# A change to a kernel

A Trainium2 kernel in raw Bass. Each change is traced through the code before it is run; then its result is given, and at the end why.

## The inputs

From the reference program:

~~~python
D_MODEL = 1024
BATCH = 1
SEQ = 512
DEPTH = 2
N_BRANCHES = 4
BRANCH_WIDTH = D_MODEL // 2
D_FF = 2816
ROPE_THETA = 10000.0
NORM_EPS = 1e-6
M2_HEAD_DIM = 64
M2_HEADS = BRANCH_WIDTH // M2_HEAD_DIM
M2_GROUPS = 2
M2_STATE = 64
M2_CONV = 4
M2_CHUNK = 128
M2_CONV_DIM = BRANCH_WIDTH + 2 * M2_GROUPS * M2_STATE
M2_IN = BRANCH_WIDTH + M2_CONV_DIM + M2_HEADS
S5_GROUP = 16
S5_GROUPS = BRANCH_WIDTH // S5_GROUP
S5_STATE = 64
S5_IN = BRANCH_WIDTH
DSA_HEAD_DIM = 64
DSA_HEADS = BRANCH_WIDTH // DSA_HEAD_DIM
DSA_IDX_HEADS = 4
DSA_IDX_DIM = 64
DSA_TOPK = 256
DSA_QBLOCK = 128
DSA_IN = 3 * BRANCH_WIDTH + DSA_IDX_HEADS * DSA_IDX_DIM + DSA_IDX_DIM + DSA_IDX_HEADS
HG_HEADS = 4
HG_KDIM = 128
HG_VDIM = BRANCH_WIDTH // HG_HEADS
HG_CHUNK = 32
HG_IN = 2 * HG_HEADS * HG_KDIM + 2 * BRANCH_WIDTH
D_IN = M2_IN + S5_IN + DSA_IN + HG_IN
IN_SPLITS = [M2_IN, M2_IN + S5_IN, M2_IN + S5_IN + DSA_IN]
kernel_name = "hybrid_gated_ssd_s5_dsa_hgrn2_macaron"
~~~

The reference program's inputs, by name, type and shape:

~~~text
x: float32 [1, 512, 1024]
positions: int32 [1, 512]
ffn1_norm: float32 [2, 1024]
ffn1_w1: float32 [2, 1024, 2816]
ffn1_w3: float32 [2, 1024, 2816]
ffn1_w2: float32 [2, 2816, 1024]
mix_norm: float32 [2, 1024]
w_in: float32 [2, 1024, 5708]
w_gate: float32 [2, 1024, 4096]
w_branch: float32 [2, 4, 512, 1024]
w_out: float32 [2, 1024, 1024]
m2_conv_w: float32 [2, 4, 768]
m2_conv_b: float32 [2, 768]
m2_dt_bias: float32 [2, 8]
m2_a_log: float32 [2, 8]
m2_d: float32 [2, 8]
m2_norm: float32 [2, 512]
s5_lam_re: float32 [2, 32, 64]
s5_lam_im: float32 [2, 32, 64]
s5_b_re: float32 [2, 32, 64, 16]
s5_b_im: float32 [2, 32, 64, 16]
s5_c_re: float32 [2, 32, 16, 64]
s5_c_im: float32 [2, 32, 16, 64]
s5_d: float32 [2, 512]
s5_log_dt: float32 [2, 32]
s5_w_glu: float32 [2, 512, 1024]
dsa_q_norm: float32 [2, 64]
dsa_k_norm: float32 [2, 64]
hg_gamma: float32 [2, 512]
hg_norm: float32 [2, 512]
ffn2_norm: float32 [2, 1024]
ffn2_w1: float32 [2, 1024, 2816]
ffn2_w3: float32 [2, 1024, 2816]
ffn2_w2: float32 [2, 2816, 1024]
~~~

## The kernel

This version passes the check below. Parts that the changes do not touch are left out, as marked.

~~~python
import math
import numpy as np
import concourse.bass as bass
from concourse import mybir
from contextlib import ExitStack
DEPTH, SEQ, DM, DFF = 2, 512, 1024, 2816
BW = DM // 2
P = 128
KT = DM // P
NB = SEQ // P
BT = BW // P
EPS = 1e-6
# ... lines 13 to 17 left out
S5_POW = 2 * S5_Q + 1
# ... lines 19 to 25 left out
FF_TILES = DFF // P
THIRDS = [8, 8, 6]
FFN_LOTS = 2 * FF_TILES + KT * len(THIRDS)
ORDER = (1, 2, 0, 3)
TURN = {g: i for i, g in enumerate(ORDER)}
# ... lines 31 to 106 left out
        elif step[0] in ("glu", "out"):
            lots.append(step)
        elif step[0] in ("gate", "branch"):
            lots.append((step[0] + str(step[1]), step[2]))
    return lots
MIX = mix_lots()
MIX_LOTS = len(MIX)
NLOT = 2 * FFN_LOTS + MIX_LOTS
MIX0, FFN2_0 = FFN_LOTS, FFN_LOTS + MIX_LOTS
def outputs_of(kind):
    return 2 if kind == "glu" or kind.startswith("branch") else 1
OUT0 = [0]
# ... lines 119 to 129 left out
LOT_AT = {MIX[_i]: MIX0 + _i for _i in range(MIX_LOTS)}
def out_at(kind, i, half=0):
    return OUT0[LOT_AT[(kind, i)]] + half
PAR_SIZES = dict(ffn1_norm=8, mix_norm=8, ffn2_norm=8, conv_w=24, conv_b=6, dt_bias=8, a_log=8, m2_d=4,
                 m2_norm=4, lam_re=16, lam_im=16, log_dt=16, s5_d=4, q_norm=1, k_norm=1, hg_norm=4)
PAR_AT, NPAR = {}, 0
# ... lines 136 to 148 left out
X_AT, H_AT, RING_AT = 0, 8, 24
MERGED_AT, YHL_AT, ARENA_AT = 48, 56, 64
CON_OFF = 97 * TILE + 96
def trunk(nc, x_in, positions, w_lots, par_in, s5_in, con_in, gamma_in, out, s5_taps):
    f32, f32r, i32, u32 = mybir.dt.float32, mybir.dt.float32r, mybir.dt.int32, mybir.dt.uint32
    ALU, ACT, AX = mybir.AluOpType, mybir.ActivationFunctionType, mybir.AxisListType
    MUL, ADD, SUB = ALU.mult, ALU.add, ALU.subtract
    AFT = ACT
    ctx = ExitStack()
    with ctx:
        def at(name, shape, dt, tile, byte=0):
            return nc.alloc_sbuf_tensor_at(name, shape, dt, offset=BASE + tile * TILE + byte)
        BASE = -(-nc.sbuf_base // 32) * 32
        x = at("x", [P, KT, SEQ], f32, X_AT)
        h_hi = at("h_hi", [P, KT, SEQ], f32r, H_AT)
        h_lo = at("h_lo", [P, KT, SEQ], f32r, H_AT + 8)
        raw = at("raw", [P, 4, 8, P], f32, RING_AT)
        w_hi = at("w_hi", [P, 4, 8, P], f32r, RING_AT + 8)
        w_lo = at("w_lo", [P, 4, 8, P], f32r, RING_AT + 16)
        merged = at("merged", [P, KT, SEQ], f32, MERGED_AT)
# ... lines 169 to 172 left out
        par = at("par", [P, NPAR], f32, 0, par_off)
# ... lines 174 to 177 left out
        epsc, warm = eps_warm[:, 0:1], eps_warm[:, 1:2]
# ... lines 179 to 187 left out
        def PC(name, i):
            return PR(name, i, i + 1)
        ident, ones = C("ident"), C("upper", P, 2 * P)
# ... lines 191 to 194 left out
        A, M, Y = ARENA_AT, MERGED_AT, YHL_AT
        g_hi = at("g_hi", [P, 8, SEQ], f32r, M)
        g_lo = at("g_lo", [P, 8, SEQ], f32r, Y)
        silu_a = at("silu_a", [P, 2, SEQ], f32, A)
        gated = at("gated", [P, 2, SEQ], f32, A + 2)
# ... lines 200 to 205 stand in the diff
        s5_ca = at("s5_ca", [P, 2, 16, S5_Q + 1, 16], f32, A + 4)
        s5_pre = at("s5_pre", [P, 2, 16, P], f32, A + 13)
        s5_cos = at("s5_cos", [P, S5_TILES, S5_CH], f32, A + 21)
# ... lines 209 to 216 stand in the diff
        s5_bb = at("s5_bb", [P, 2, 16, 16], f32, 0, extra + 6 * TILE)
        s5_tap = at("s5_tap", [P, 4, 2 * P], f32, 0, extra)
        s5_s = at("s5_s", [P, 2, S5_TILES, S5_CH + 1], f32, 0, extra)
        s5_v = at("s5_v", [P, 32, 4, 16], f32, A)
# ... lines 221 to 272 left out
        gtmp = at("gtmp", [P, 6, DEPTH, 4], f32, ARENA_AT + 22)
        o_nat = at("o_nat", [P, NB, DM], f32, ARENA_AT)
# ... lines 275 to 281 stand in the diff
            gel_done glu_y_done y_hi_done y_done small_psum small_done merge_used  da_sq da_ms
            da_rms da_qn da_rot da_rot_done da_rel da_relu da_score da_logit da_max da_exp da_prob
# ... lines 284 to 288 left out
        for name in LAYER:
            sems[name] = ctx.enter_context(nc.semaphore(name))
        for name in """go_sp go_act go_dve go_pe c_con c_rest c_freq c_x0 c_x1 c_x2 c_x3 c_pos c_gam p_x p_xt p_ang p_trig p_gam1 p_gam2 p_seq
                e_x e_o e_out""".split():
            sems[name] = ctx.enter_context(nc.semaphore(name))
        S = sems
        first, last = sems[LAYER[0]].num, sems["layer_end"].num
        assert last - first == len(LAYER) - 1
        raw_in = [S["raw_in%d" % i] for i in range(4)]
        free = [S["free%d" % i] for i in range(4)]
        block = ctx.enter_context(nc.Block())
        def wait_out(eng, t):
            eng.wait_ge(S["out_done"], t + 1)
        def wait_taken(eng, t):
            t0, it = t if isinstance(t, tuple) else (t, 0)
            if isinstance(t, tuple) or t >= 0:
                eng.wait_ge(free[t0 % 4], it + (t0 // 4 + 1))
        def end_of_layer(eng, go):
            eng.drain()
            eng.sem_inc(S["layer_end"], 1)
            eng.wait_ge(go, 1)
            eng.sem_clear(go)
        def split_hi(act, n0, it=0):
            if isinstance(it, int) and n0 >= NLOT:
                return
            s = n0 % 4
            act.wait_ge(raw_in[s], 16 * (it + n0 // 4 + 1))
            if n0 >= 4:
                act.wait_ge(S["out_done"], USED_AT[n0 - 4] + 4 * it)
            act.activation(w_hi[:, s], raw[:, s], AFT.Copy).then_inc(S["hi_done"], 1)
        def split_lo(eng, n0, it=0):
            if isinstance(it, int) and n0 >= NLOT:
                return
# ... lines 322 to 327 stand in the diff
            y = s5_y2[:, :, P * f:P * (f + 1)].rearrange("p t (j e o) -> p e j t o", e=2, o=16)
            return y[:, e]
        class Order:
            def __init__(self, eng, sem):
                self.eng, self.sem, self.n = eng, sem, 0
            def do(self, ins):
                self.n += 1
                ins.then_inc(self.sem, 1)
                return self.n
# ... lines 337 to 339 left out
        def _(pe):
            def gemm(n0, it, xh, xl, nk, k0=0, t0=None, ready=None):
                s, t0 = n0 % 4, OUT0[n0] if t0 is None else t0
                begin(n0, it, t0)
                for k in range(nk):
                    if ready is not None:
                        pe.wait_ge(S[ready[0]], ready[1] + k + 1)
                    m = passes(bank[t0 % 4], s, k0 + k, xh, xl, k, nk)
                m.then_inc(S["out_done"], 1)
            def begin(n0, it, t0):
                pe.wait_ge(S["lo_done"], it * 4 + (n0 + 1))
                if t0 >= 4:
                    pe.wait_ge(free[t0 % 4], it + t0 // 4)
            def passes(b, s, kw, xh, xl, k, nk):
# ... lines 354 to 366 stand in the diff
                s, w = n0 % 4, P * lots
                pe.wait_ge(S["lo_done"], n0 + lots)
                per = NB // lots
                for b in range(NB):
                    t = OUT0[n0] + b // per
                    if b % per == 0:
                        pe.wait_ge(free[t % 4], t // 4)
# ... lines 374 to 376 left out
                    for k in range(KT):
                        pe.matmul(o, h_hi[:, k, tok], wh[:, :, k], start=(k == 0), stop=False)
                        pe.matmul(o, h_lo[:, k, tok], wh[:, :, k], start=False, stop=False)
                        m = pe.matmul(o, h_hi[:, k, tok], wl[:, :, k], start=False, stop=(k == KT - 1))
                    if b % per == per - 1:
# ... lines 382 to 403 stand in the diff
                        for j in range(4):
                            gemm(n + j, it, g_hi, g_lo, J, ready=("g_done", g0 - J) if j == 0 else None)
# ... lines 406 to 408 left out
            def s5_taps_of():
                pe.wait_ge(S["s5_ca_ready"], 1)
                for st in range(S5_TILES):
                    q, jt = st % 4, st // 4
                    for c in range(2):
# ... lines 414 to 426 stand in the diff
                for s4 in range(4):
# ... lines 428 to 434 stand in the diff
                        pe.matmul(o, xh[:, s4], w_hi[:, :, k], start=(k == 0), stop=False)
                        pe.matmul(o, xl[:, s4], w_hi[:, :, k], start=False, stop=False)
# ... lines 437 to 446 stand in the diff
                pass
            def glu(i):
                n = LOT_AT[("glu", i)]
                for half in range(2):
                    gemm(n, 0, gel_hi, gel_lo, BT, k0=4 * half, t0=OUT0[n] + half,
                         ready=("gel_done", 0) if i == half == 0 else None)
            def turn_small():
                wait_taken(pe, out_at("small", 0))
# ... lines 455 to 461 left out
            def branch(g, pair):
                n, ready = LOT_AT[("branch%d" % g, pair)], None
                if pair == 0:
                    ready = ("y_done", BT * TURN[g])
                    if g == 2:
                        pe.wait_ge(S["y_done"], BT * (TURN[g] + 1))
                for half in range(2):
                    gemm(n, 0, y_hi, y_lo, BT, k0=BT * half, t0=OUT0[n] + half, ready=None if half else ready)
# ... lines 470 to 475 stand in the diff
                    for i in range(4):
                        m = pe.transpose(bank[S5_W_BANK[j]][:, P * i:P * (i + 1)], s5_pre[:, j // 4, 4 * (j % 4) + i],
                                         ident)
                    m.then_inc(S["s5_w_psum"], 1)
            def s5_turn():
                for s4 in range(4):
                    wait_taken(pe, out_at("u", s4))
# ... lines 483 to 571 left out
            def turn(u, e):
# ... lines 573 to 756 left out
            for b in range(NB):
                pe.wait_ge(S["c_x%d" % b], 16)
                for i in range(KT):
                    m = pe.transpose(bank[i][:, P * b:P * (b + 1)], x_nat[:, b, P * i:P * (i + 1)], ident)
                    if b == NB - 1:
                        m.then_inc(S["p_x"], 1)
# ... lines 763 to 769 stand in the diff
                end_of_layer(pe, S["go_pe"])
            for b in range(NB):
# ... lines 772 to 777 left out
        def _(sp):
            first_cols, freq = CON_AT["blk"], CON_AT["invfreq"]
            sp.dma_start(pos_i[:, :], positions.partition_broadcast(P)).then_inc(S["c_pos"], 16)
            sp.dma_start(con[:, freq:NCON], con_in[:, freq:NCON]).then_inc(S["c_freq"], 16)
            sp.dma_start(gam[:, :, :], gamma_in).then_inc(S["c_gam"], 16)
# ... lines 783 to 794 stand in the diff
                sp.dma_start(s5_bc[:, :, :, :].rearrange("p a b c -> p (a b c)"), s5_in[layer, :, 0:1024]) \
                  .then_inc(S["s5_in"], 16)
                sp.dma_start(s5_bp[:, :, :, :].rearrange("p a b c -> p (a b c)"), s5_in[layer, :, 1024:2048]) \
                  .then_inc(S["s5_in"], 16)
                def ring(first, to):
                    with sp.Fori(first, to) as it:
                        for s in range(4):
                            sp.wait_ge(S["lo_done"], it * 4 + (s - 3))
                            sp.dma_start(raw[:, s].rearrange("p k m -> p (k m)"),
                                         w_lots[layer * NLOT + it * 4 + s]).then_inc(raw_in[s], 16)
                ring(1, MIX0 // 4)
                sp.wait_ge(S["s5_tap_d"], 4)
                taps = s5_taps.rearrange("i (j g) c -> g i j c", g=8)
                for g in range(8):
                    sp.dma_start(taps[g], s5_tap[16 * g:16 * g + 16]).then_inc(S["s5_tap_out"], 16)
                ring(MIX0 // 4, MIX0 // 4 + 1)
                sp.wait_ge(S["s5_tap_out"], 16 * 8)
                sp.wait_ge(S["out_done"], OUT0[MIX0])
# ... lines 813 to 823 stand in the diff
                sp.wait_ge(S["e_o"], 2 * (b + 1))
                sp.dma_start(out[P * b:P * (b + 1), :], o_nat[:, b]).then_inc(S["e_out"], 16)
            sp.wait_ge(S["e_out"], 16 * NB)
        @block.gpsimd
        def _(pool):
            def after(kind, i):
                split_lo(pool, LOT_AT[(kind, i)] + 4)
            seq = Order(pool, S["pool_seq"])
# ... lines 832 to 838 left out
            def s5_matrices():
# ... lines 840 to 843 left out
                pool.tensor_tensor(s5_mag[:, :, :], s5_k[:, 12].unsqueeze(2).broadcast_to(wide),
                                   C("cnz").unsqueeze(1).broadcast_to(wide), MUL).then_inc(S["s5_mag_ready"], 1)
# ... lines 846 to 856 left out
                pool.sem_inc(S["s5_ca_ready"], 1)
# ... lines 858 to 866 left out
            def mixing():
                pool.wait_ge(S["lo_done"], MIX0 + 4)
                for step in SCRIPT:
# ... lines 870 to 876 left out
                            after(step[1], i)
                    elif step[0] in ("glu", "out"):
# ... lines 879 to 889 stand in the diff
        def _(act):
# ... lines 891 to 937 stand in the diff
                                split_hi(act, n + j + 4, it)
                        if which == 0:
                            s5_prepare(2 * th + 1)
                    n += KT
            def s5_prepare(phase):
                pw = lambda i: s5_pw[:, i].rearrange("p a b -> p (a b)")
                if phase == 0:
                    act.wait_ge(S["par_in"], 16)
                    act.activation(s5_k[:, 0], PR("log_dt"), AFT.Exp).then_inc(S["s5_step"], 1)
                elif phase == 1:
                    act.wait_ge(S["s5_args"], 1)
                    act.activation(pw(0), pw(0), AFT.Exp).then_inc(S["s5_powers"], 1)
                    act.activation(s5_k[:, 12], s5_k[:, 11], AFT.Exp).then_inc(S["s5_powers"], 1)
                    chain(act.activation(pw(2), pw(1), AFT.Abs))
                    act.activation(pw(3), pw(1), AFT.Sin, scale=2 * PI).then_inc(S["s5_powers"], 1)
                    act.activation(pw(2), pw(2), AFT.Sin, scale=-2 * PI, bias=half_pi[:, :]).then_inc(S["s5_powers"], 1)
                elif phase == 2:
                    act.wait_ge(S["s5_phase"], 1)
                    chain(act.activation(s5_cos[:, :, :], s5_sin[:, :, :], AFT.Abs))
                    act.activation(s5_sin[:, :, :], s5_sin[:, :, :], AFT.Sin, scale=2 * PI).then_inc(S["s5_rot"], 1)
# ... lines 958 to 964 left out
            def evac(dst, n, func=AFT.Copy, **kw):
# ... lines 966 to 968 left out
                act.activation(dst, src, func, **kw).then_inc(free[t % 4], 1)
# ... lines 970 to 974 left out
            def pair(kind, i):
                n, dst = LOT_AT[(kind, i)], da_v if kind == "v" else hv
                for half in range(2):
# ... lines 978 to 980 left out
                    act.activation(dst[:, 2 * half:2 * half + 2, P * i:P * (i + 2)], src, AFT.Copy) \
                       .then_inc(free[t % 4], 1)
                split_hi(act, n + 4)
                split_hi(act, n + 5)
            def lot(kind, i):
                n = LOT_AT[(kind, i)]
                if kind == "small":
                    t = OUT0[n]
                    wait_out(act, t)
                    act.activation(small_t[0:12, :], bank[t % 4][0:12, :], AFT.Copy).then_inc(free[t % 4], 1)
# ... lines 991 to 1011 left out
                elif kind == "hg":
                    evac(hg[:, i], n, AFT.Tanh, scale=0.5)
# ... lines 1014 to 1025 stand in the diff
                act.activation(small[:, :, :], src, AFT.Copy).then_inc(S["small_done"], 1)
            def gate(g, i):
                n = LOT_AT[("gate%d" % g, i)]
# ... lines 1029 to 1032 left out
                act.activation(gate_th[:, i % 2], bank[t % 4][:, :], AFT.Tanh, scale=0.5).then_inc(free[t % 4], 1)
                split_hi(act, n + 4)
            def branch(g, pair):
                split_hi(act, LOT_AT[("branch%d" % g, pair)] + 4)
            def merge(g, pair):
# ... lines 1038 to 1050 stand in the diff
                    act.activation(s5_w[:, j // 4, 4 * (j % 4):4 * (j % 4) + 4].rearrange("p a b -> p (a b)"),
                                   bank[S5_W_BANK[j]][:, :], AFT.Copy).then_inc(S["s5_w_done"], 1)
# ... lines 1053 to 1059 left out
            def s5_out(phase):
                if phase:
                    for f in range(2):
                        act.wait_ge(S["s5_y"], f + 1)
                        act.activation(y_columns(f, 0), y_bank(f, 0), AFT.Copy).then_inc(S["s5_y2_act"], 1)
            def s5_back():
                pass
            def s5_end():
                for i in range(4):
# ... lines 1069 to 1076 left out
                    act.activation(gel_hi[:, i], gel[:, i % 2], AFT.Copy).then_inc(S["gel_hi_done"], 1)
            def glu(i):
# ... lines 1079 to 1083 left out
                act.activation(glu_th[:, i % 2], bank[t % 4][:, :], AFT.Tanh, scale=0.5).then_inc(free[t % 4], 1)
# ... lines 1085 to 1116 left out
            def exps(u):
                hp, b = UNITS[u]
                w = P * (b + 1)
                for v in (2 * u, 2 * u + 1):
                    act.wait_ge(S["da_max"], v + 1)
                    act.activation(da_p[:, v % 4, 0:w], da_p[:, v % 4, 0:w], AFT.Exp, scale=0.125,
                                   bias=da_st[:, v, 1:2], accum_out=da_st[:, v, 2:3]).then_inc(S["da_exp"], 1)
# ... lines 1124 to 1212 left out
            def hg_gates(h, phase):
# ... lines 1214 to 1223 left out
                else:
# ... lines 1225 to 1229 left out
                    act.activation(X[3], X[3], AFT.Exp).then_inc(S["hg_el"], 1)
            def hg_head(h, phase):
# ... lines 1232 to 1235 left out
                elif phase == 2:
                    act.wait_ge(S["hg_op"], h + 1)
                    for j in range(NB):
                        act.activation(he[:, h % 2, 3, P * j:P * (j + 1)], bank[5][:, P * j:P * (j + 1)], AFT.Square,
                                       scale=P ** -0.5, accum_out=hst[:, h % 2, 0, j:j + 1]).then_inc(S["hg_sq"], 1)
                    act.wait_ge(S["hg_sq"], NB * (h + 1))
                    chain(act.activation(hst[:, h % 2, 1], hst[:, h % 2, 0], AFT.Ln, bias=epsc[:, :]))
                    act.activation(hst[:, h % 2, 1], hst[:, h % 2, 1], AFT.Exp, scale=-0.5).then_inc(S["hg_rms"], 1)
# ... lines 1244 to 1261 left out
            act.wait_ge(S["p_ang"], 2)
            act.activation(rope_sin[:, :], ang[:, 0], AFT.Sin).then_inc(S["p_trig"], 1)
# ... lines 1264 to 1288 stand in the diff
                    act.wait_ge(S["e_x"], 2 * b + half + 1)
                    act.activation(o_nat[:, b, BW * half:BW * (half + 1)], bank[2 * b + half][:, :], AFT.Copy) \
                       .then_inc(S["e_o"], 1)
        @block.vector
        def _(dve):
            seq = Order(dve, S["dve_seq"])
            do, need = seq.do, seq.need
            def chain(ins):
                need(do(ins))
            V = dve
            def add_square(r, i):
                V.wait_ge(S["sq_done"], KT * r + i + 1)
                if i == 0:
                    if r:
                        V.wait_ge(S["sq_sums"], r)
                    V.tensor_copy(sq_sum[:, :], sq[:, 0]).then_inc(S["sq_used"], 1)
# ... lines 1305 to 1343 stand in the diff
                             .then_inc(S["g_done"], 1)
                    n, g0 = n + 2 * J, g0 + J
# ... lines 1346 to 1352 stand in the diff
                        V.scalar_tensor_tensor(x[:, i], bank[t % 4][:, :], 0.5, x[:, i], MUL, ADD) \
# ... lines 1354 to 1365 stand in the diff
                    n += KT
            TT, TS, STT = V.tensor_tensor, V.tensor_scalar, V.scalar_tensor_tensor
            def low_y(g, i, src, scale=None):
# ... lines 1369 to 1372 left out
            def lot(kind, i):
                pass
            def pair(kind, i):
# ... lines 1376 to 1390 stand in the diff
                pass
            def branch(g, pair):
                pass
            def merge(g, pair):
                for e in range(2):
# ... lines 1396 to 1399 left out
                    STT(gate_th[:, e], gate_th[:, e], 1.0, bank[tp % 4][:, :], ADD, MUL).then_inc(free[tp % 4], 1)
                    wait_taken(V, tp)
                    if TURN[g] == 0:
                        V.tensor_copy(merged[:, i], gate_th[:, e]).then_inc(S["merge_used"], 1)
                    else:
                        V.wait_ge(S["merge_used"], KT * (TURN[g] - 1) + i + 1)
                        TT(merged[:, i], merged[:, i], gate_th[:, e], ADD).then_inc(S["merge_used"], 1)
            K = lambda i: s5_k[:, i]
            def s5_prepare(phase):
# ... lines 1409 to 1411 left out
                if phase == 0:
# ... lines 1413 to 1422 left out
                    TT(pw(1), pw(1), pw(2), SUB).then_inc(S["s5_args"], 1)
# ... lines 1424 to 1457 left out
                elif phase == 4:
                    V.wait_ge(S["s5_tap_done"], 1)
                    for j in range(4):
# ... lines 1461 to 1467 stand in the diff
                for j in (2, 3):
                    V.wait_ge(S["s5_u_psum"], j + 1)
                    V.tensor_copy(s5_u[:, 8 * j:8 * j + 8].rearrange("p a b -> p (a b)"), bank[4 + j][:, :]) \
                     .then_inc(S["s5_u_done"], 1)
            def s5_in_():
# ... lines 1473 to 1486 left out
                V.sem_inc(S["s5_bu_used"], 1)
# ... lines 1488 to 1524 left out
            def da_norm(g, phase):
                gain = ("q_norm", "k_norm")[g]
# ... lines 1527 to 1791 left out
            for l in range(DEPTH):
                ins = V.tensor_tensor(gtmp[:, 0, l], gam[:, l], gtmp[:, 2, 0], SUB)
# ... lines 1794 to 1800 left out
            pdo(V.reciprocal(gtmp[:, 3, 0], gtmp[:, 3, 0]))
            pdo(V.memset(lower[:, 0], 0.0))
            for l in range(1, DEPTH):
# ... lines 1804 to 1829 stand in the diff
    import concourse.bacc as _bacc
# ... lines 1831 to 1841 left out
        for J in THIRDS:
# ... lines 1843 to 1866 left out
    parts["glu"] = _np.concatenate([w[:, 0:4], w[:, 4:8]], 3)
    parts["out"] = lots(a["w_out"])
# ... lines 1869 to 1874 stand in the diff
        return _np.repeat(v[:, None, :], P, 1)
    par = dict(ffn1_norm=cols(a["ffn1_norm"]), mix_norm=cols(a["mix_norm"]), ffn2_norm=cols(a["ffn2_norm"]),
               conv_w=_np.concatenate([cols(a["m2_conv_w"][:, k]) for k in range(4)], 2), conv_b=cols(a["m2_conv_b"]),
               dt_bias=rows(a["m2_dt_bias"]), a_log=rows(a["m2_a_log"]), m2_d=cols(_np.repeat(a["m2_d"], 64, 1)),
               m2_norm=cols(a["m2_norm"]), lam_re=cols(a["s5_lam_re"].reshape(DEPTH, -1)),
               lam_im=cols(a["s5_lam_im"].reshape(DEPTH, -1)), log_dt=cols(_np.repeat(a["s5_log_dt"], 64, 1)),
# ... lines 1881 to 1886 stand in the diff
        v = a[name] if perm is None else a[name].transpose(0, 1, 3, 2)
        v = v.reshape(DEPTH, 16, 2, 64, 16)
# ... lines 1889 to 1923 left out
~~~

## The check

Each version is built for the chip and then run in the instruction-level simulator with its race detector on. The run must end, and the outputs must be finite and agree with the reference within bounds. A version can fail by a data race, a semaphore race, a deadlock, NaN or inf, wrong values, a read of memory that it has not written, or a refusal by the build. The simulator fills memory that was never written with NaN and refuses most reads of bytes that still belong to an earlier tile.

## Change 1, to the kernel above

~~~diff
--- before.py
+++ after.py
@@ -200,6 +200,9 @@
         sq = at("sq", [P, 2, SEQ], f32, A + 28)
         sq_sum = at("sq_sum", [P, SEQ], f32, A + 27)
         rms = at("rms", [P, NB], f32, A + 30)
+        rstd = at("rstd", [P, SEQ], f32, A + 28, 256)
+        mg_hi = at("mg_hi", [P, KT, SEQ], f32r, A + 12)
+        mg_lo = at("mg_lo", [P, KT, SEQ], f32r, A + 1)
         normed = at("normed", [P, 2, SEQ], f32, A + 31)
         gate_th = at("gate_th", [P, 2, SEQ], f32, A + 10)
         extra = -(-(tail + 704 + 2 * TILE + 32) // 32) * 32
@@ -209,8 +212,8 @@
         s5_sin = at("s5_sin", [P, S5_TILES, S5_CH], f32, A + 23)
         s5_mag = at("s5_mag", [P, S5_TILES, S5_CH], f32, A + 25)
         s5_tmp = at("s5_tmp", [P, 4 * (S5_Q + 1) * 16], f32, A + 27)
-        s5_k = at("s5_k", [P, 24, 16], f32, A + 29)
-        s5_pw = at("s5_pw", [P, 5, 16, S5_POW], f32, A + 29, 1536)
+        s5_k = at("s5_k", [P, 24, 16], f32, A + 29, 1216)
+        s5_pw = at("s5_pw", [P, 5, 16, S5_POW], f32, A + 30, 704)
         s5_bc = at("s5_bc", [P, 4, 16, 16], f32, 0, extra)
         s5_bp = at("s5_bp", [P, 2, 16, 32], f32, 0, extra + 2 * TILE)
         s5_bbp = at("s5_bbp", [P, 2, 16, 32], f32, 0, extra + 4 * TILE)
@@ -275,7 +278,8 @@
         banks = nc.alloc_psum_tensor("bank", [P, 8, SEQ], f32)
         bank = [banks[:, i] for i in range(8)]
         LAYER = """raw_in0 raw_in1 raw_in2 raw_in3 hi_done lo_done out_done free0 free1 free2 free3 sq_done sq_used
-            sq_sums rstd_ready rstd_spread rms_ready normed_ready h_hi_done h_done g_hi_done g_done act_seq
+            sq_sums rstd_ready rms_ready normed_ready h_step h_hi_done h_done silu_done gated_done g_hi_done g_done
+            mg_hi_done mg_done act_seq
             dve_seq par_in s5_in s5_step s5_args s5_powers s5_phase s5_rot s5_aj pool_seq s5_ca_ready s5_mag_ready
             s5_gen s5_tap_psum s5_tap_done s5_tap_d s5_tap_out s5_t_in s5_w_psum s5_w_done s5_u_psum
             s5_u_done s5_bu s5_bu_used s5_state s5_taps_in s5_y s5_y2_act s5_y2_dve s5_back s5_y_used m2_zs gel_hi_done
@@ -322,6 +326,8 @@
             s = n0 % 4
             eng.wait_ge(S["hi_done"], n0 + 1 + 4 * it)
             eng.tensor_tensor(w_lo[:, s], raw[:, s], w_hi[:, s].bitcast(f32), SUB).then_inc(S["lo_done"], 1)
+        GAIN = ("ffn1_norm", "mix_norm", "ffn2_norm", "ffn1_norm")
+        H_RAW = (0, KT, 3 * KT, 4 * KT)
         def y_bank(f, e):
             return bank[4 + 2 * f + e][:, :].rearrange("p (j t o) -> p j t o", t=S5_Q, o=16)
         def y_columns(f, e):
@@ -354,13 +360,13 @@
                 pe.matmul(b[:, :], w_hi[:, s, kw], xh[:, k], start=(k == 0), stop=False)
                 pe.matmul(b[:, :], w_hi[:, s, kw], xl[:, k], start=False, stop=False)
                 return pe.matmul(b[:, :], w_lo[:, s, kw], xh[:, k], start=False, stop=(k == nk - 1))
-            def gemm_first(n0, it, ready):
+            def gemm_first(n0, xh, xl, ready, base):
                 for n in (n0, n0 + 1):
-                    begin(n, it, OUT0[n])
+                    begin(n, 0, OUT0[n])
                 for k in range(KT):
-                    pe.wait_ge(S["h_done"], ready + k + 1)
+                    pe.wait_ge(S[ready], base + k + 1)
                     for n in (n0, n0 + 1):
-                        m = passes(bank[OUT0[n] % 4], n % 4, k, h_hi, h_lo, k, KT)
+                        m = passes(bank[OUT0[n] % 4], n % 4, k, xh, xl, k, KT)
                         if k == KT - 1:
                             m.then_inc(S["out_done"], 1)
             def gemm_tokens(n0, cols, lots=1):
@@ -382,22 +388,20 @@
                         m.then_inc(S["out_done"], 1)
             def norm_sums(r):
                 pe.wait_ge(S["sq_used"], KT * (r + 1))
-                for b in range(NB):
-                    m = pe.matmul(bank[7][:, b:b + 1], sq_sum[:, P * b:P * (b + 1)], ones[:, 0:1], start=True, stop=True)
-                m.then_inc(S["sq_sums"], 1)
-                pe.wait_ge(S["rstd_ready"], r + 1)
-                for b in range(NB):
-                    m = pe.matmul(bank[6][:, P * b:P * (b + 1)], rms[:, b:b + 1].broadcast_to([P, P]), ident,
-                                  start=True, stop=True)
-                m.then_inc(S["rstd_spread"], 1)
+                if r == 1:
+                    for s4 in range(4):
+                        pe.matmul(bank[7][:, s4:s4 + 1], sq_sum[:, s4::4], ones[:, 0:1], start=True, stop=True)
+                pe.matmul(bank[6][:, :], ones, sq_sum[:, :], start=True, stop=True).then_inc(S["sq_sums"], 1)
             def ffn(which, nb):
-                norm_sums(2 * which)
                 n, g0 = nb, FF_TILES * which
                 for th, J in enumerate(THIRDS):
-                    with pe.Fori(0, J // 2) as it:
-                        if n == nb:
-                            gemm_first(n, it, KT * 3 * which)
-                        for j in range(2 if n == nb else 0, 4):
+                    if th == 0:
+                        gemm_first(n, h_hi, h_lo, "h_done", H_RAW[2 * which])
+                        norm_sums(2 * which)
+                        for j in (2, 3):
+                            gemm(n + j, 0, h_hi, h_lo, KT)
+                    with pe.Fori(1 if th == 0 else 0, J // 2) as it:
+                        for j in range(4):
                             gemm(n + j, it, h_hi, h_lo, KT)
                     n, g0 = n + 2 * J, g0 + J
                     with pe.Fori(0, 2) as it:
@@ -414,13 +418,8 @@
                         m = pe.matmul(bank[4][32 * q:32 * q + 32, P * jt:P * (jt + 1)], s5_bbp[:, c, st],
                                       s5_ca[:, c, st, 0:S5_Q], start=(c == 0), stop=(c == 1))
                 m.then_inc(S["s5_tap_psum"], 1)
-            def gemm_h(n):
-                first = LOT_AT[("out", 0)]
-                if n in (first, first + 1):
-                    if n == first:
-                        gemm_first(n, 0, KT * 2)
-                    return
-                gemm(n, 0, h_hi, h_lo, KT)
+            def gemm_h(n, ready=None):
+                gemm(n, 0, h_hi, h_lo, KT, ready=ready)
             def quad(kind, i):
                 n0 = LOT_AT[(kind, i)]
                 pe.wait_ge(S["lo_done"], n0 + 4)
@@ -428,7 +427,7 @@
                     t = OUT0[n0] + s4
                     pe.wait_ge(free[t % 4], t // 4)
                 for k in range(KT):
-                    pe.wait_ge(S["h_done"], KT + k + 1)
+                    pe.wait_ge(S["h_done"], H_RAW[1] + k + 1)
                     xh, xl = (x_[:, k].rearrange("p (c s) -> p s c", s=4) for x_ in (h_hi, h_lo))
                     for s4 in range(4):
                         o = bank[(OUT0[n0] + s4) % 4][:, :]
@@ -437,10 +436,19 @@
                         m = pe.matmul(o, xh[:, s4], w_lo[:, :, k], start=False, stop=(k == KT - 1))
                         if k == KT - 1:
                             m.then_inc(S["out_done"], 1)
+                    if k < KT - 1:
+                        m.then_inc(S["h_step"], 1)
+                    if k == 1:
+                        norm_sums(1)
             def lot(kind, i):
-                gemm_h(LOT_AT[(kind, i)])
+                n = LOT_AT[(kind, i)]
+                gemm_h(n, ready=("h_done", 2 * KT) if n == MIX0 + 4 else None)
             def out(i):
-                gemm_h(LOT_AT[("out", i)])
+                n = LOT_AT[("out", i)]
+                if i == 0:
+                    gemm_first(n, mg_hi, mg_lo, "mg_done", 0)
+                elif i > 1:
+                    gemm(n, 0, mg_hi, mg_lo, KT)
             def pair(kind, i):
                 gemm_tokens(LOT_AT[(kind, i)], P, 2)
             def out_start(phase):
@@ -470,6 +478,8 @@
             def s5_w_(phase):
                 if phase == 0:
                     pe.wait_ge(S["s5_gen"], 1)
+                elif phase == 1:
+                    pe.wait_ge(S["rstd_ready"], 2)
                 for j in S5_W_TURNS[phase]:
                     if j >= 4:
                         pe.wait_ge(S["s5_w_done"], j - 3)
@@ -763,7 +773,6 @@
             pe.wait_ge(S["p_xt"], KT)
             with pe.Fori(0, DEPTH) as layer:
                 ffn(0, 0)
-                norm_sums(1)
                 pe.wait_ge(S["c_rest"], 16)
                 mixing()
                 ffn(1, FFN2_0)
@@ -783,12 +792,11 @@
             sp.dma_start(con[:, 0:first_cols], con_in[:, 0:first_cols]).then_inc(S["c_con"], 16)
             for b in range(NB):
                 sp.dma_start(x_nat[:, b], x_in[P * b:P * (b + 1), :]).then_inc(S["c_x%d" % b], 16)
+            sp.dma_start(par[:, :], par_in[0]).then_inc(S["par_in"], 16)
+            for n in range(4):
+                sp.dma_start(raw[:, n].rearrange("p k m -> p (k m)"), w_lots[n]).then_inc(raw_in[n], 16)
             sp.dma_start(con[:, first_cols:freq], con_in[:, first_cols:freq]).then_inc(S["c_rest"], 16)
             with sp.Fori(0, DEPTH) as layer:
-                sp.dma_start(par[:, :], par_in[layer]).then_inc(S["par_in"], 16)
-                for n in range(4):
-                    sp.dma_start(raw[:, n].rearrange("p k m -> p (k m)"), w_lots[layer * NLOT + n]) \
-                      .then_inc(raw_in[n], 16)
                 sp.wait_ge(S["p_xt"], KT)
                 sp.wait_ge(S["p_gam2"], 1)
                 sp.wait_ge(S["p_trig"], 3)
@@ -813,11 +821,22 @@
                 for i in range(S5_Q):
                     sp.dma_start(s5_t[16 * i:16 * i + 16], s5_taps[:, :, P - 16 * i:2 * P - 16 * i]) \
                       .then_inc(S["s5_taps_in"], 16)
-                ring(MIX0 // 4 + 1, NLOT // 4)
+                turn = FFN2_0 // 4 + 3
+                ring(MIX0 // 4 + 1, turn)
+                sp.wait_ge(S["h_done"], H_RAW[2] + KT)
+                sp.dma_start(par[:, :], par_in[layer + 1]).then_inc(S["par_in"], 16)
+                ring(turn, NLOT // 4)
                 for n in range(NLOT // 4 * 4, NLOT):
                     sp.wait_ge(S["lo_done"], n - 3)
                     sp.dma_start(raw[:, n % 4].rearrange("p k m -> p (k m)"), w_lots[layer * NLOT + n]) \
                       .then_inc(raw_in[n % 4], 16)
+                sp.wait_ge(S["lo_done"], NLOT)
+                for n in range(4):
+                    sp.dma_start(raw[:, n].rearrange("p k m -> p (k m)"), w_lots[layer * NLOT + NLOT + n]) \
+                      .then_inc(raw_in[n], 16)
+                for n in range(4):
+                    sp.wait_ge(raw_in[n], 16 * (len(range(n, NLOT, 4)) + 1))
+                sp.wait_ge(S["par_in"], 32)
                 end_of_layer(sp, S["go_sp"])
             sp.wait_ge(S["c_rest"], 16)
             for b in range(NB):
@@ -879,11 +898,27 @@
                         after(*step)
                     elif step[0] in ("gate", "branch"):
                         after(step[0] + str(step[1]), step[2])
+            for i in range(KT):
+                pool.wait_ge(S["p_xt"], i + 1)
+                if i >= 2:
+                    pool.wait_ge(S["sq_used"], i - 1)
+                pool.tensor_tensor(sq[:, i % 2], x[:, i], x[:, i], MUL).then_inc(S["sq_done"], 1)
+                pool.wait_ge(S["sq_done"], i + 1)
+                if i == 0:
+                    pool.tensor_copy(sq_sum[:, :], sq[:, 0]).then_inc(S["sq_used"], 1)
+                else:
+                    pool.wait_ge(S["sq_used"], i)
+                    pool.tensor_tensor(sq_sum[:, :], sq_sum[:, :], sq[:, i % 2], ADD).then_inc(S["sq_used"], 1)
             with pool.Fori(0, DEPTH) as layer:
                 s5_matrices()
                 mixing()
                 pool.wait_ge(S["layer_end"], 4)
                 pool.sem_clear(range(first, last + 1))
+                for n in range(4):
+                    pool.sem_inc(raw_in[n], 16)
+                pool.sem_inc(S["par_in"], 16)
+                for name in ("sq_done", "sq_used", "h_hi_done", "h_done"):
+                    pool.sem_inc(S[name], KT)
                 for go in ("go_sp", "go_act", "go_dve", "go_pe"):
                     pool.sem_inc(S[go], 1)
         @block.scalar
@@ -891,47 +926,46 @@
             seq = Order(act, S["act_seq"])
             def chain(ins):
                 seq.need(seq.do(ins))
-            def square(r, i, t=None):
-                if t is not None:
-                    wait_taken(act, t)
+            def tile_of(r, i, t):
+                wait_taken(act, t)
+                if r == 3 and i == 0:
+                    act.wait_ge(S["par_in"], 32)
+                act.activation(h_hi[:, i], x[:, i], AFT.Copy, scale=PC(GAIN[r], i)).then_inc(S["h_hi_done"], 1)
                 if KT * r + i >= 2:
                     act.wait_ge(S["sq_used"], KT * r + i - 1)
                 act.activation(sq[:, i % 2], x[:, i], AFT.Square).then_inc(S["sq_done"], 1)
-                if i == KT - 2:
-                    act.activation(warm, epsc, AFT.Sqrt)
-            def norm(r):
-                if r == 0:
-                    split_hi(act, 0)
-                    split_hi(act, 1)
+                if i == KT - 2 and r < 3:
+                    act.activation(warm, epsc, AFT.Ln)
+            def rstd_of(r):
                 act.wait_ge(S["sq_sums"], r + 1)
-                act.activation(rms[:, 0:NB], bank[7][:, 0:NB], AFT.Sqrt, scale=1.0 / DM, bias=epsc[:, :]) \
-                   .then_inc(S["rms_ready"], 1)
-                for i in range(KT):
-                    act.wait_ge(S["normed_ready"], KT * r + i + 1)
-                    act.activation(h_hi[:, i], normed[:, i % 2], AFT.Copy).then_inc(S["h_hi_done"], 1)
+                if r == 1:
+                    seq.do(act.activation(rms[:, 0:4], bank[7][:, 0:4], AFT.Ln, scale=1.0 / DM, bias=epsc[:, :]))
+                chain(act.activation(rstd[:, :], bank[6][:, :], AFT.Ln, scale=1.0 / DM, bias=epsc[:, :]))
+                if r == 1:
+                    act.activation(rms[:, 0:4], rms[:, 0:4], AFT.Exp, scale=-0.5).then_inc(S["rms_ready"], 1)
+                act.activation(rstd[:, :], rstd[:, :], AFT.Exp, scale=-0.5).then_inc(S["rstd_ready"], 1)
             def ffn(which, nb):
                 n, g0 = nb, FF_TILES * which
+                rstd_of(2 * which)
                 for th, J in enumerate(THIRDS):
                     with act.Fori(0, J // 2) as it:
                         for q in range(2):
                             na, nbb = n + 2 * q, n + 2 * q + 1
-                            ta, tb = OUT0[na], OUT0[nbb]
-                            act.wait_ge(S["out_done"], it * 4 + (ta + 1))
-                            if tb >= 4:
-                                act.wait_ge(free[tb % 4], it + tb // 4)
-                            act.activation(silu_a[:, q], bank[ta % 4][:, :], AFT.Silu).then_inc(free[ta % 4], 1)
+                            ta = OUT0[na]
+                            act.wait_ge(free[ta % 4], it + (ta // 4 + 1))
+                            act.activation(silu_a[:, q], silu_a[:, q], AFT.Silu).then_inc(S["silu_done"], 1)
                             split_hi(act, na + 4, it)
                             split_hi(act, nbb + 4, it)
-                            act.wait_ge(free[tb % 4], it + (tb // 4 + 1))
+                            act.wait_ge(S["gated_done"], it * 2 + (g0 + q + 1))
                             act.activation(g_hi[:, it * 2 + q], gated[:, q], AFT.Copy).then_inc(S["g_hi_done"], 1)
-                    n += 2 * J
+                    n, g0 = n + 2 * J, g0 + J
                     if which == 0:
                         s5_prepare(2 * th)
                     if th == len(THIRDS) - 1:
                         for j in range(KT):
                             split_hi(act, n + j + 4)
-                            if which == 0 and j >= 1:
-                                square(1, j - 1, (OUT0[n + j - 1], 0))
+                            if j >= 1:
+                                tile_of(2 * which + 1, j - 1, (OUT0[n + j - 1], 0))
                     else:
                         with act.Fori(0, 2) as it:
                             for j in range(4):
@@ -1014,12 +1048,11 @@
             def out(i):
                 split_hi(act, LOT_AT[("out", i)] + 4)
                 if i:
-                    square(2, i - 1, (out_at("out", i - 1), 0))
+                    tile_of(2, i - 1, (out_at("out", i - 1), 0))
             def out_start(phase):
-                wait_out(act, out_at("gate3", KT - 1))
                 for i in (range(KT - 2), range(KT - 2, KT))[phase]:
                     act.wait_ge(S["merge_used"], KT * (len(ORDER) - 1) + i + 1)
-                    act.activation(h_hi[:, i], merged[:, i], AFT.Copy).then_inc(S["h_hi_done"], 1)
+                    act.activation(mg_hi[:, i], merged[:, i], AFT.Copy).then_inc(S["mg_hi_done"], 1)
             def turn_small():
                 act.wait_ge(S["small_psum"], 1)
                 src = bank[7][:, 0:64].rearrange("p (b m) -> p b m", m=16)[:, :, 0:12]
@@ -1038,13 +1071,23 @@
                 pass
             def quad(kind, i):
                 n = LOT_AT[(kind, i)]
+                rstd_of(1)
+                for k in range(KT):
+                    act.wait_ge(S["normed_ready"], k + 1)
+                    if k < KT - 1:
+                        act.wait_ge(S["h_step"], k + 1)
+                    else:
+                        split_hi(act, n + 4)
+                        wait_out(act, OUT0[n] + 3)
+                    act.activation(h_hi[:, k], normed[:, k % 2], AFT.Copy).then_inc(S["h_hi_done"], 1)
+                act.wait_ge(S["rms_ready"], 1)
                 for s4 in range(4):
                     t = OUT0[n] + s4
                     wait_out(act, t)
-                    act.activation(s5_v[:, :, s4], bank[t % 4][:, :].rearrange("p (g i) -> p g i", i=16), AFT.Copy) \
-                       .then_inc(free[t % 4], 1)
-                for j in range(4):
-                    split_hi(act, n + 4 + j)
+                    act.activation(s5_v[:, :, s4], bank[t % 4][:, :].rearrange("p (g i) -> p g i", i=16), AFT.Copy,
+                                   scale=rms[:, s4:s4 + 1]).then_inc(free[t % 4], 1)
+                    if s4 < 3:
+                        split_hi(act, n + 5 + s4)
             def s5_w_(phase):
                 for j in S5_W_TURNS[phase]:
                     act.wait_ge(S["s5_w_psum"], j + 1)
@@ -1264,25 +1307,22 @@
             act.activation(rope_cos[:, :], ang[:, 1], AFT.Sin, scale=-1.0, bias=half_pi[:, :]).then_inc(S["p_trig"], 1)
             act.wait_ge(S["p_gam1"], 1)
             act.activation(gtmp[:, 1], gtmp[:, 0], AFT.Exp).then_inc(S["p_trig"], 1)
+            act.wait_ge(S["par_in"], 16)
             for i in range(KT):
                 act.wait_ge(S["p_x"], i + 1)
+                act.activation(h_hi[:, i], bank[i][:, :], AFT.Copy, scale=PC(GAIN[0], i)).then_inc(S["h_hi_done"], 1)
                 act.activation(x[:, i], bank[i][:, :], AFT.Copy).then_inc(S["p_xt"], 1)
-            act.wait_ge(S["p_xt"], KT)
             with act.Fori(0, DEPTH) as layer:
                 seq.n = 0
-                for i in range(KT):
-                    square(0, i)
-                norm(0)
-                split_hi(act, 2)
-                split_hi(act, 3)
+                for n in range(4):
+                    split_hi(act, n)
                 ffn(0, 0)
-                square(1, KT - 1, (OUT0[FFN_LOTS - 1], 0))
-                norm(1)
+                tile_of(1, KT - 1, (OUT0[FFN_LOTS - 1], 0))
                 act.wait_ge(S["c_rest"], 16)
                 mixing()
-                square(2, KT - 1, (out_at("out", KT - 1), 0))
-                norm(2)
+                tile_of(2, KT - 1, (out_at("out", KT - 1), 0))
                 ffn(1, FFN2_0)
+                tile_of(3, KT - 1, (OUT0[NLOT - 1], 0))
                 end_of_layer(act, S["go_act"])
             for b in range(NB):
                 for half in range(2):
@@ -1305,39 +1345,43 @@
                 else:
                     V.wait_ge(S["sq_used"], KT * r + i)
                     V.tensor_tensor(sq_sum[:, :], sq_sum[:, :], sq[:, i % 2], ADD).then_inc(S["sq_used"], 1)
-            def square_sums(r):
-                for i in range(KT):
-                    add_square(r, i)
-            def norm(r, gain):
-                V.wait_ge(S["rms_ready"], r + 1)
-                V.reciprocal(rms[:, 0:NB], rms[:, 0:NB]).then_inc(S["rstd_ready"], 1)
-                V.wait_ge(S["rstd_spread"], r + 1)
-                h0 = KT * (3 * r // 2)
-                if r == 0:
-                    V.wait_ge(S["par_in"], 16)
-                def low(i):
-                    V.wait_ge(S["h_hi_done"], h0 + i + 1)
+            def low(r, i):
+                V.wait_ge(S["h_hi_done"], H_RAW[r] + i + 1)
+                V.scalar_tensor_tensor(h_lo[:, i], x[:, i], PC(GAIN[r], i), h_hi[:, i].bitcast(f32), MUL, SUB) \
+                 .then_inc(S["h_done"], 1)
+            def tile_of(r, i):
+                add_square(r, i)
+                low(r, i)
+            def normalise_h():
+                V.wait_ge(S["rstd_ready"], 2)
+                def rest(i):
+                    V.wait_ge(S["h_hi_done"], 2 * KT + i + 1)
                     V.tensor_tensor(h_lo[:, i], normed[:, i % 2], h_hi[:, i].bitcast(f32), SUB) \
                      .then_inc(S["h_done"], 1)
                 for i in range(KT):
                     if i >= 2:
-                        V.wait_ge(S["h_done"], h0 + i - 1)
-                    V.scalar_tensor_tensor(normed[:, i % 2], x[:, i], PC(gain, i), bank[6][:, :], MUL, MUL) \
+                        V.wait_ge(S["h_done"], 2 * KT + i - 1)
+                    V.scalar_tensor_tensor(normed[:, i % 2], x[:, i], PC(GAIN[1], i), rstd[:, :], MUL, MUL) \
                      .then_inc(S["normed_ready"], 1)
                     if i:
-                        low(i - 1)
-                low(KT - 1)
+                        rest(i - 1)
+                rest(KT - 1)
             def ffn(which, nb):
                 n, g0 = nb, FF_TILES * which
+                V.wait_ge(S["rstd_ready"], 2 * which + 1)
                 for th, J in enumerate(THIRDS):
                     with V.Fori(0, J // 2) as it:
                         for q in range(2):
                             na, nbb = n + 2 * q, n + 2 * q + 1
                             ta, tb = OUT0[na], OUT0[nbb]
                             split_lo(V, na + 4, it)
-                            V.wait_ge(free[ta % 4], it + (ta // 4 + 1))
+                            V.wait_ge(S["out_done"], it * 4 + (ta + 1))
+                            V.tensor_tensor(silu_a[:, q], bank[ta % 4][:, :], rstd[:, :], MUL).then_inc(free[ta % 4], 1)
                             V.wait_ge(S["out_done"], it * 4 + (tb + 1))
-                            V.tensor_tensor(gated[:, q], silu_a[:, q], bank[tb % 4][:, :], MUL).then_inc(free[tb % 4], 1)
+                            V.tensor_tensor(gated[:, q], bank[tb % 4][:, :], rstd[:, :], MUL).then_inc(free[tb % 4], 1)
+                            V.wait_ge(free[tb % 4], it + (tb // 4 + 1))
+                            V.wait_ge(S["silu_done"], it * 2 + (g0 + q + 1))
+                            V.tensor_tensor(gated[:, q], gated[:, q], silu_a[:, q], MUL).then_inc(S["gated_done"], 1)
                             split_lo(V, nbb + 4, it)
                             V.wait_ge(S["g_hi_done"], it * 2 + (g0 + q + 1))
                             V.tensor_tensor(g_lo[:, it * 2 + q], gated[:, q], g_hi[:, it * 2 + q].bitcast(f32), SUB) \
@@ -1346,7 +1390,6 @@
                     if which == 0:
                         s5_prepare(2 * th)
                     def down(j, it):
-                        split_lo(V, n + j + 4, it)
                         t = OUT0[n + j]
                         V.wait_ge(S["out_done"], it * 4 + (t + 1))
                         i = it * 4 + j if not isinstance(it, int) else j
@@ -1354,12 +1397,14 @@
                          .then_inc(free[t % 4], 1)
                     if th == len(THIRDS) - 1:
                         for j in range(KT):
+                            split_lo(V, n + j + 4, 0)
+                            if j:
+                                tile_of(2 * which + 1, j - 1)
                             down(j, 0)
-                            if which == 0 and j >= 2:
-                                add_square(1, j - 2)
                     else:
                         with V.Fori(0, 2) as it:
                             for j in range(4):
+                                split_lo(V, n + j + 4, it)
                                 down(j, it)
                         if which == 0:
                             s5_prepare(2 * th + 1)
@@ -1376,15 +1421,15 @@
                 pass
             def out(i):
                 t = out_at("out", i)
+                if i:
+                    tile_of(2, i - 1)
                 wait_out(V, t)
                 STT(x[:, i], bank[t % 4][:, :], 0.5, x[:, i], MUL, ADD).then_inc(free[t % 4], 1)
-                if i >= 2:
-                    add_square(2, i - 2)
             def out_start(phase):
                 for i in (range(KT - 2), range(KT - 2, KT))[phase]:
                     V.wait_ge(S["merge_used"], KT * (len(ORDER) - 1) + i + 1)
-                    V.wait_ge(S["h_hi_done"], KT * 2 + i + 1)
-                    TT(h_lo[:, i], merged[:, i], h_hi[:, i].bitcast(f32), SUB).then_inc(S["h_done"], 1)
+                    V.wait_ge(S["mg_hi_done"], i + 1)
+                    TT(mg_lo[:, i], merged[:, i], mg_hi[:, i].bitcast(f32), SUB).then_inc(S["mg_done"], 1)
             def turn_small():
                 pass
             def gate(g, i):
@@ -1461,7 +1506,7 @@
                         tap = s5_tap[:, j, P:P + 16]
                         STT(tap, C("eye16"), PC("s5_d", j), tap, MUL, ADD).then_inc(S["s5_tap_d"], 1)
             def quad(kind, i):
-                pass
+                normalise_h()
             def s5_w_(phase):
                 pass
             def s5_turn():
@@ -1804,26 +1849,23 @@
                 pdo(V.tensor_tensor(gtmp[:, 4, 0], gtmp[:, 1, l], gtmp[:, 3, 0], MUL))
                 pdo(V.tensor_tensor(lower[:, l], lower[:, l - 1], gtmp[:, 4, 0], ADD))
             V.sem_inc(S["p_gam2"], 1)
+            V.wait_ge(S["par_in"], 16)
+            for i in range(KT):
+                V.wait_ge(S["p_xt"], i + 1)
+                low(0, i)
             with V.Fori(0, DEPTH) as layer:
                 seq.n = 0
-                square_sums(0)
-                split_lo(V, 0)
-                split_lo(V, 1)
-                norm(0, "ffn1_norm")
-                split_lo(V, 2)
-                split_lo(V, 3)
+                for n in range(4):
+                    split_lo(V, n)
                 ffn(0, 0)
-                add_square(1, KT - 2)
-                add_square(1, KT - 1)
-                norm(1, "mix_norm")
+                tile_of(1, KT - 1)
                 V.wait_ge(S["c_con"], 16)
                 V.wait_ge(S["c_rest"], 16)
                 mixing(layer)
-                add_square(2, KT - 2)
-                add_square(2, KT - 1)
-                norm(2, "ffn2_norm")
+                tile_of(2, KT - 1)
                 V.wait_ge(S["lo_done"], FFN2_0 + 4)
                 ffn(1, FFN2_0)
+                tile_of(3, KT - 1)
                 end_of_layer(V, S["go_dve"])
 def kernel(**inputs):
     import numpy as _np
@@ -1869,6 +1911,7 @@
     stream = ffn_lots(a["ffn1_w1"], a["ffn1_w3"], a["ffn1_w2"]) + [parts[kind][:, i] for kind, i in MIX] \
         + ffn_lots(a["ffn2_w1"], a["ffn2_w3"], a["ffn2_w2"])
     w_lots = _np.stack(stream, 1).reshape(DEPTH * NLOT, P, 8 * P)
+    w_lots = _np.concatenate([w_lots, _np.zeros((4, P, 8 * P), w_lots.dtype)], 0)
     def cols(v):
         return v.reshape(DEPTH, -1, P).transpose(0, 2, 1)
     def rows(v):
@@ -1881,6 +1924,7 @@
                s5_d=cols(a["s5_d"]), q_norm=cols(_np.tile(a["dsa_q_norm"], 2)), k_norm=cols(_np.tile(a["dsa_k_norm"], 2)),
                hg_norm=cols(a["hg_norm"]))
     par = _np.concatenate([par[k] for k in PAR_SIZES], 2)
+    par = _np.concatenate([par, _np.zeros_like(par[:1])], 0)
     s5_in = _np.zeros((DEPTH, P, 2048), _np.float32)
     s5_own, s5_pad = s5_in[:, :, :1024].reshape(DEPTH, P, 4, 16, 16), s5_in[:, :, 1024:].reshape(DEPTH, P, 2, 16, 32)
     for i, (name, perm) in enumerate((("s5_b_re", None), ("s5_b_im", None), ("s5_c_re", 1), ("s5_c_im", 1))):
~~~

### Trace

1. Hunks in order.
 - `rstd` (A+28, byte 256), `mg_hi`, `mg_lo` are new; `s5_k`, `s5_pw` move.
 - LAYER gains `h_step`, `silu_done`, `gated_done`, `mg_hi_done`, `mg_done` and loses `rstd_spread`. GAIN and H_RAW = (0, 8, 24, 32) appear.
 - PE: `gemm_first` takes operands; `norm_sums` spreads the sum into bank 6 by `ones`; `ffn` peels the first trip; `quad` signals `h_step`; `out` reads `mg_*`; `s5_w_` waits on `rstd_ready`.
 - SP: par and the first four lots are fetched one layer ahead.
 - Pool: squares x in the prologue, presets semaphores after the clear.
 - ACT: `tile_of`, `rstd_of`; Silu now runs in place on `silu_a`.
 - DVE: `low`, `tile_of`, `normalise_h`; scales both banks by `rstd` in `ffn`; uses `mg_*` in `out_start`.
 - Host: four zero lots and one zero par row.

2. Layout. With 2048-byte tiles, `sq` covers A+28 to A+30, so `rstd` (A+28+256 to A+29+256) lies inside it. Can a square overwrite a live `rstd`? In layer 0 Pool's squares end before `sq_used` reaches 8, and `norm_sums(0)` waits for that 8 before ACT can pass `sq_sums` 1 and write `rstd`. In the last third, ACT's `tile_of` waits `free` of a down output, which DVE increments after its gated work. That overlap is ordered.

3. `s5_k` holds 24*16*4 = 1536 bytes from A+29+1216, so it ends at A+30+704, where `s5_pw` begins. `rms` at A+30 falls on row 13 of `s5_k`. Whether row 13 is still read after `rstd_of(1)` depends on lines left out; no finding is taken from it.

4. Counters over a layer. `h_done`: raw tiles 1 to 8, mixing raw 9 to 16, normalised 17 to 24 (`2 * KT + i + 1`), then 25 to 32 and 33 to 40. This matches H_RAW. After the clear Pool adds KT to `sq_done`, `sq_used`, `h_hi_done`, `h_done`, and 16 to each `raw_in` and `par_in`, before any `go_*` increment. Each engine waits its go semaphore, so the presets are ordered with their waits.

5. SP at the tail. It waits `lo_done` NLOT before refilling the four raw slots, and then waits each `raw_in[n]` for `len(range(n, NLOT, 4)) + 1` lots, which is exact. Index layer*NLOT+NLOT+n in the last layer lands on the four appended zero lots, and `par_in[layer + 1]` on the appended row. The par overwrite waits `h_done` 32, after the ffn2 gains were used. In bounds and ordered with the printed gain reads.

6. `norm_sums`: `ones` as stationary and `sq_sum` as moving give a [128, 512] sum in bank 6, one 2 KiB bank, legal under the Trainium skill's PSUM page. The four bank 7 columns each start a group, and nothing accumulates across them. Stride-4 columns match `quad`'s token order 4c+s4.

7. Now the ffn loop, first trip: layer 0, `ffn(0, 0)`, it = 0, q = 0, so na = 0, nbb = 1, ta = 0, tb = 1. Before the loop ACT ran `for n in range(4): split_hi(act, n)`, so `hi_done` = 4. DVE ran split_lo 0 to 3, so `lo_done` = 4. PE runs `gemm_first(0, ...)` with `h_done` at 8, then `norm_sums(0)`, then lots 2 and 3: `out_done` reaches 4. `rstd_of(0)` takes ACT to `rstd_ready` = 1. DVE passes `V.wait_ge(S["rstd_ready"], 1)`.

8. DVE's next line is the kept `split_lo(V, na + 4, it)` with n0 = 4. Its body does `eng.wait_ge(S["hi_done"], n0 + 1 + 4 * it)`, which is `hi_done` >= 5. Only after that come `V.wait_ge(S["out_done"], ...)` and `V.tensor_tensor(silu_a[:, q], bank[ta % 4][:, :], rstd[:, :], MUL).then_inc(free[ta % 4], 1)`.

9. ACT's first line in the same trip is `act.wait_ge(free[ta % 4], it + (ta // 4 + 1))`, which is `free[0]` >= 1. Then Silu, and only then `split_hi(act, na + 4, it)`, the instruction that takes `hi_done` from 4 to 5.

10. Does anything else break this ring? `free[0]` in layer 0 before this point: the prologue evacuations increment `p_xt` and `h_hi_done`, Pool's prologue increments `sq_done` and `sq_used`, and `norm_sums` and `rstd_of` touch no `free`. `hi_done` is incremented only in `split_hi`, on ACT, whose sequencer stands at the `free[0]` wait. `s5_prepare(0)` on ACT comes after the Fori loop. The early return in `split_lo` needs n0 >= NLOT; NLOT is at least 136 from the two ffn parts, so n0 = 4 does not return. The wait stands.

11. In the version before, ACT waited `out_done` and its own Silu incremented `free[ta % 4]`, followed by `split_hi(na + 4)`. DVE's leading `split_lo` then had a supplier that did not depend on DVE. The change moved the evacuation of bank ta to DVE behind that `split_lo`, and turned ACT's wait toward DVE. The two waits now face each other: DVE on `hi_done` 5 (has 4), ACT on `free[0]` 1 (has 0).

12. The rest stops behind it. PE's Fori(1, 4) needs `lo_done` 5 in `begin`, which DVE would supply. SP's ring can fetch lot 4 (needs `lo_done` 1), yet that only raises `raw_in[0]`. Pool reaches waits fed by `s5_prepare` or `lo_done` MIX0+4.

13. Remaining places briefly. The `mg_hi`/`mg_lo` writes follow `merge_used` of the last branch, and `silu_a` over `mg_lo` in ffn2 comes only after all out tiles. The `gated`/`silu_a` reuse is covered by `g_hi_done` and `gated_done`. Prologue buffers such as `x_nat` and `ang` have left-out addresses, so an overlap with the early `sq`, `h_hi` or `h_lo` writes cannot be settled.

14. Weighing: the cycle of steps 8 to 10 rests on printed lines and is met on every schedule in the first trip of the first ffn. The layout questions of steps 3 and 13 are open and at most possible. The forecast is a hang with ACT at `free[0]` and DVE at `hi_done`.

Verdict before the run: it deadlocks (chance of passing: 3 in 100).

### Result

The version deadlocked.

~~~text
DeadlockException: Deadlock detected!
simulate(): machine quiescent with 54 timeline(s) still parked — deadlock:
  core 0 I-10974: parked on SemWait { wait: SyncWait { sync_type: semaphore, id: 105, ant_name: Some("lo_done"), wait_mode: sem_ge_reg, wait_value: None, wait_reg: Some("SP_tmp_6034") }, receive_overhead_ns: 0 }
  core 0 I-328: parked on SemWait { wait: SyncWait { sync_type: semaphore, id: 105, ant_name: Some("lo_done"), wait_mode: sem_ge_reg, wait_value: None, wait_reg: Some("PE_tmp_325") }, receive_overhead_ns: 29 }
~~~

## Trying a fix

Steps 8 to 10 already found this fault. The message shows two of the 54 parked timelines, both waiting on `lo_done`: the SP one through `SP_tmp_6034`, the PE one through `PE_tmp_325`. DVE must free bank `ta` before its own `split_lo`.

~~~diff
--- before.py
+++ after.py
@@ -1375,7 +1375,7 @@
                             na, nbb = n + 2 * q, n + 2 * q + 1
                             ta, tb = OUT0[na], OUT0[nbb]
-                            split_lo(V, na + 4, it)
                             V.wait_ge(S["out_done"], it * 4 + (ta + 1))
                             V.tensor_tensor(silu_a[:, q], bank[ta % 4][:, :], rstd[:, :], MUL).then_inc(free[ta % 4], 1)
+                            split_lo(V, na + 4, it)
                             V.wait_ge(S["out_done"], it * 4 + (tb + 1))
                             V.tensor_tensor(gated[:, q], bank[tb % 4][:, :], rstd[:, :], MUL).then_inc(free[tb % 4], 1)
~~~

`out_done` for `ta` needs nothing from this trip's `split_lo`, so `free` rises, ACT runs Silu and `split_hi`, and `hi_done` reaches 5. `begin` skips `free` while `t0 < 4`; there `lo_done` alone protects the banks, and the new order keeps each evacuation ahead of it. The counts do not change. The main risk is a race or stale overlap in left-out addresses, such as `mg_hi`, `mg_lo` or `s5_k` row 13, that the hang hid. Chance of passing: 77 in 100.

The patched version passed the check.

The run confirms that the deadlock is gone and that no race, stale overlap or wrong value showed in the simulator; the patched version was not run on a chip. It cures the fault with one moved line. It gives up nothing: the moved `split_lo` waits for a `split_hi` that ACT issues only after the evacuation, so the low split could never run ahead of it. The try counts `mg_hi`, `mg_lo` and `s5_k` among left-out addresses, but their addresses are printed; what is left out is some of the tensors and uses that could overlap them. The code shows one weak place, mended by nobody: `begin` tests `t0 >= 4` without `it`, so it skips the `free` wait on later trips.

## Why change 1 failed

The deciding rule comes from the code: a wait cannot be met by an increment queued behind a wait that depends on it. In the kernel before the change, ACT waited on `out_done` and freed the bank itself, so its split did not depend on anything that DVE had queued behind the leading `split_lo`. A chip would hang too, since the Trainium skill's page on debugging hangs names unsatisfiable semaphore waits as a cause.

The trace in hindsight. The forecast was right. Steps 8 and 9 decided it, and step 10 closed the ring by ruling out other suppliers of `free[0]` and `hi_done`. Step 12 stops short: it follows only lot 4, while `lo_done` = 4 meets the ring's waits 1, 2, 3 and 4, so SP can fetch lots 4 to 7 and parks needing 5. Its PE figure of 5 is correct. Step 11 says too much where it calls the old supplier independent of DVE: `out_done` still needed earlier `lo_done` increments from DVE, but none queued behind the leading `split_lo`.

Step 3 left row 13 of `s5_k` open, and step 13 left `x_nat` and `ang` open, both on left-out lines. The deadlock settles neither; the patched version keeps those placements and passed the simulator, which says nothing about the chip.

To carry over. When a bank evacuation moves from one engine to another, list in issue order the waits of both engines, and of any engine that supplies them, for the first trip and for a later one. Check that no wait depends, directly or through other engines, on an increment queued behind that same wait, and include the waits hidden in helpers such as `split_lo`. Check too that the moved evacuation still precedes whatever lets the bank be written again.
